# A change to a kernel

A Trainium2 kernel in Tile for eight cores. Each change is traced through the code before it is run; then its result is given, and at the end why.

## The inputs

From the reference program:

~~~python
D_MODEL = 1024
BATCH = 1
SEQ = 256
DEPTH = 2
CHUNK = 64
N_MIXERS = 2
NORM_EPS = 1e-6
ATTN_HEADS = 16
ATTN_KV_HEADS = 4
ATTN_HEAD_DIM = 64
ATTN_GROUP = ATTN_HEADS // ATTN_KV_HEADS
ATTN_WINDOW = 128
WINDOW_CHUNKS = ATTN_WINDOW // CHUNK
ROPE_THETA = 10000.0
ATTN_IN_DIM = (ATTN_HEADS + 2 * ATTN_KV_HEADS) * ATTN_HEAD_DIM
HGRN_HEADS = 8
HGRN_KEY_DIM = D_MODEL // HGRN_HEADS
HGRN_VAL_DIM = D_MODEL // HGRN_HEADS
HGRN_IN_DIM = 4 * D_MODEL
PEER_HEADS = 8
PEER_N_KEYS = 128
PEER_N_EXPERTS = PEER_N_KEYS * PEER_N_KEYS
PEER_TOPK = 16
PEER_QUERY_DIM = 256
PEER_HALF = PEER_QUERY_DIM // 2
PEER_BLOCK = 128
N_ATTN_LAYERS = (DEPTH + N_MIXERS - 1) // N_MIXERS
N_HGRN_LAYERS = DEPTH // N_MIXERS
kernel_name = "hybrid_swa_hgrn2_peer_trunk"
_drawn_inputs = setup_float32
def setup_float32(seed: int = 0) -> dict:
    key = jax.random.key(0)
    ks = jax.random.split(key, 16)
    f32 = jnp.float32
    nrm = lambda k, shape, scale: jax.random.normal(k, shape, f32) * scale
    return {
        'x': nrm(ks[0], (BATCH, SEQ, D_MODEL), 1.0),
        'mixer_norm': 1.0 + nrm(ks[1], (DEPTH, D_MODEL), 0.01),
        'attn_w_in': nrm(ks[2], (N_ATTN_LAYERS, D_MODEL, ATTN_IN_DIM), D_MODEL ** -0.5),
        'attn_sinks': nrm(ks[3], (N_ATTN_LAYERS, ATTN_HEADS), 0.5),
        'attn_w_out': nrm(ks[4], (N_ATTN_LAYERS, ATTN_HEADS * ATTN_HEAD_DIM, D_MODEL), (ATTN_HEADS * ATTN_HEAD_DIM) ** -0.5),
        'hgrn_w_in': nrm(ks[5], (N_HGRN_LAYERS, D_MODEL, HGRN_IN_DIM), D_MODEL ** -0.5),
        'hgrn_lb_raw': nrm(ks[6], (N_HGRN_LAYERS, HGRN_HEADS * HGRN_KEY_DIM), 0.5),
        'hgrn_out_norm': 1.0 + nrm(ks[7], (N_HGRN_LAYERS, HGRN_VAL_DIM), 0.01),
        'hgrn_w_out': nrm(ks[8], (N_HGRN_LAYERS, D_MODEL, D_MODEL), D_MODEL ** -0.5),
        'ffn_norm': 1.0 + nrm(ks[9], (DEPTH, D_MODEL), 0.01),
        'peer_w_q': nrm(ks[10], (DEPTH, D_MODEL, PEER_HEADS * PEER_QUERY_DIM), D_MODEL ** -0.5),
        'peer_sub_keys': nrm(ks[11], (DEPTH, PEER_HEADS, 2, PEER_N_KEYS, PEER_HALF), PEER_HALF ** -0.5),
        'peer_u': nrm(ks[12], (DEPTH, PEER_N_EXPERTS, D_MODEL), D_MODEL ** -0.5),
        'peer_v': nrm(ks[13], (DEPTH, PEER_N_EXPERTS, D_MODEL), D_MODEL ** -0.5),
        'final_norm': 1.0 + nrm(ks[14], (D_MODEL,), 0.01),
    }
def setup_float32(seed=0):
    import zlib
    import numpy as np
    out = dict(_drawn_inputs(seed))
    spreads = {}
    factors = {'mixer_norm': 6.552,
     'attn_sinks': 8.0,
     'hgrn_out_norm': 42.442,
     'ffn_norm': 25.16,
     'peer_sub_keys': 2.669,
     'peer_u': 2.932,
     'final_norm': 33.047}
    for name, (base, spread) in spreads.items():
        noise = np.random.default_rng([zlib.crc32(name.encode()), seed]).standard_normal(out[name].shape)
        drawn = base * np.exp(spread * noise) if base else spread * noise
        out[name] = __import__('jax').numpy.asarray(drawn.astype(out[name].dtype))
    for name, factor in factors.items():
        out[name] = (out[name] * factor).astype(out[name].dtype)
    return out
def setup_inputs():
    return {k: jnp.asarray(v).astype(jnp.bfloat16) for k, v in setup_float32(0).items()}
~~~

## The kernel

This version passes the check below. Parts that the changes do not touch are left out, as marked.

~~~python
import numpy as np
import ml_dtypes
from concourse import mybir
import concourse.bass as bass
BF = mybir.dt.bfloat16
F32 = mybir.dt.float32
U16 = mybir.dt.uint16
U32 = mybir.dt.uint32
AF = mybir.ActivationFunctionType
OP = mybir.AluOpType
# ... lines 11 to 16 stand in the diff
def _tables():
    p = np.arange(128)
    bf = ml_dtypes.bfloat16
    ident = np.eye(128)
    iota = np.broadcast_to(np.arange(128)[None, :], (128, 128))
    grid = np.broadcast_to(np.repeat(np.arange(16), 16)[None, :], (128, 256))
    stack = (p[:, None] % 32 == np.arange(32)[None, :]).astype(np.float64)
    blk = (p[:, None] // 32 == np.arange(4)[None, :]).astype(np.float64)
    ones = np.ones((128, 128))
    cb = np.concatenate([ident, iota, grid, stack, blk, ones], 1).astype(bf)
    pos = np.arange(256, dtype=np.float64)
    inv = 10000.0 ** (-np.arange(0, 64, 2, dtype=np.float64) / 64)
    ang = (pos.astype(np.float32)[:, None] * inv.astype(np.float32)[None, :]).astype(np.float64)
    cos = np.concatenate([np.cos(ang), np.cos(ang)], 1).reshape(2, 128, 64).transpose(1, 0, 2).reshape(128, 128)
    sin = np.concatenate([-np.sin(ang), np.sin(ang)], 1).reshape(2, 128, 64).transpose(1, 0, 2).reshape(128, 128)
    cf = np.concatenate([ident, cos, sin], 1).astype(np.float32)
    s = p[:, None]
    t = p[None, :]
    m = []
    for l in range(7):
# ... lines 37 to 52 stand in the diff
            n = cc.remote_dma_broadcast_einops(dst, src, remote_sem=recv, **kw)
            cc.wait_inc(recv, n, acquire=[dst])
    def a2a(dst, src):
        exchange(dst, src, rearrange="R p S f -> S p R f")
# ... lines 57 to 62 stand in the diff
    pt = es.enter_context(tc.psum_pool(name="pt", bufs=2))
    def bank(shape, dt=F32):
        return ps.tile(shape, dt, name="bank", tag="bank")
# ... lines 66 to 71 stand in the diff
    identb = cb[:, 0:128]
    iota = cb[:, 128:256]
    grid = cb[:, 256:512].rearrange("p (i k) -> p i k", i=16)
    stack = cb[:, 512:544]
    blk = cb[:, 544:548]
    onesb = cb[:, 548:676]
    identf = cf[:, 0:128]
# ... lines 79 to 84 stand in the diff
    kT = pp.tile([128, 2, 2, 128], BF, name="kT")
    iotaT = pp.tile([128, 128, 16], BF, name="iotaT")
    ap_ = ExitStack()
    at = ap_.enter_context(tc.sbuf_pool(name="at", bufs=1))
    xn_ = at.tile([128, 2, 1024], BF, name="xnat")
    w = at.tile([128, 8, 256], BF, name="w")
    sk = at.tile([128, 2], BF, name="sk")
    Y.dma_start(out=cb[:], in_=cb_d[:])
    xv = ins["x"][0].rearrange("(j p) d -> p j d", p=128)
    Y.dma_start(out=xn_[:, 0], in_=xv[:, 0])
    Y.dma_start(out=xn_[:, 1], in_=xv[:, 1])
    Y.dma_start(out=gr[0:16, :], in_=ins["mixer_norm"].rearrange("l (k p) -> (l k) p", p=128))
    Y.dma_start(out=gr[16:32, :], in_=ins["ffn_norm"].rearrange("l (k p) -> (l k) p", p=128))
    Y.dma_start(out=gr[32:40, :], in_=ins["final_norm"].rearrange("(k p) -> k p", p=128))
    Y.dma_start(out=gr[40:41, :], in_=ins["hgrn_out_norm"][:, :])
    wv_ = ins["attn_w_in"][0].rearrange("(k p) c -> p k c", p=128)
    kvh = pid // 2
    Y.dma_start(out=w[:, :, 0:128], in_=wv_[:, :, bass.ds(pid * 128, 128)])
    Y.dma_start(out=w[:, :, 128:192], in_=wv_[:, :, bass.ds(kvh * 64 + 1024, 64)])
    Y.dma_start(out=w[:, :, 192:256], in_=wv_[:, :, bass.ds(kvh * 64 + 1280, 64)])
    Y.dma_start(out=cf[:], in_=cf_d[:])
    Y.dma_start(out=sk[:], in_=ins["attn_sinks"][0:1, bass.ds(pid * 2, 2)].partition_broadcast(128))
    G.tensor_copy(iotaT[:], iota.unsqueeze(2).broadcast_to([128, 128, 16]))
    def gate(dst, ev):
        S.copy(dst, ev)
    def load_wq(l, ev=None):
        t = pp.tile([128, 8, 256], BF, name=f"wq{l}", tag="wq")
        if ev is not None:
            gate(t[0:1, 0, 0:1], ev)
        Y.dma_start(out=t[:], in_=ins["peer_w_q"][l].rearrange("(k p) c -> p k c", p=128)[:, :, bass.ds(pid * 256, 256)])
        return t
    def load_keys(l, ev=None):
        kn = pp.tile([128, 2, 128], BF, name="kn", tag="kn")
        if ev is not None:
            gate(kn[0:1, 0, 0:1], ev)
        Y.dma_start(out=kn[:], in_=ins["peer_sub_keys"][l, bass.ds(pid, 1)].rearrange("h c k d -> k (h c) d"))
        return kn
    def turn_keys(l, kn):
        b = pt.tile([128, 2, 128], BF, name="tb", tag="tb")
        for i in range(2):
            T.transpose(b[:, i], kn[:, i], identb)
        V.tensor_copy(kT[:, l], b[:])
    def load_wo(dst, w_, ev=None):
        wv = w_.rearrange("(k p) c -> p k c", p=128)
        for k in range(0, 8, 2):
# ... lines 130 to 159 stand in the diff
            vts[l][c] = t
    load_wo(wo, ins["attn_w_out"][0])
    gb = pt.tile([128, 41], BF, name="tb", tag="tb")
    T.transpose(gb[:], gr[:], identb[0:41, 0:41])
    V.tensor_copy(gT[:], gb[:])
    g_mix = [gT[:, 0:8], gT[:, 8:16]]
    g_ffn = [gT[:, 16:24], gT[:, 24:32]]
    g_fin = gT[:, 32:40]
    g_hg = gT[:, 40:41]
    xT = at.tile([128, 8, 256], BF, name="xT")
    for j in range(2):
        b = pt.tile([128, 8, 128], BF, name="tb", tag="tb")
        for k in range(8):
            T.transpose(b[:, k], xn_[:, j, k * 128 : (k + 1) * 128], identb)
        if j == 0:
            V.tensor_copy(xT[:, :, 0:128], b[:])
        else:
            S.copy(xT[:, :, 128:256], b[:])
# ... lines 178 to 180 left out
    for j in range(2):
        S.activation(sq[:], xn_[:, j], AF.Square, accum_out=ssq[:, j : j + 1])
    S.activation(rs[:], ssq[:], AF.Ln, scale=1.0 / 1024, bias=eps[:])
    S.activation(rs[:], rs[:], AF.Exp, scale=-0.5)
    whi = at.tile([128, 8, 256], BF, name="whi")
    wlo = at.tile([128, 8, 256], BF, name="wlo")
    for k in range(8):
        V.tensor_scalar(whi[:, k], w[:, k], g_mix[0][:, k : k + 1], None, OP.mult)
    for k in range(8):
        V.scalar_tensor_tensor(wlo[:, k], w[:, k], g_mix[0][:, k : k + 1], whi[:, k], OP.mult, OP.subtract)
    xo = pp.tile([128, 8, 32], BF, name="xo")
    V.tensor_copy(xo[:], xT[:, :, bass.ds(pid * 32, 32)])
    qkv = bank([128, 2, 256])
    for j in range(2):
        for k in range(8):
            for i, ww in enumerate((whi, wlo)):
                T.matmul(qkv[:, j], xT[:, k, j * 128 : (j + 1) * 128], ww[:, k], start=(k == 0 and i == 0), stop=(k == 7 and i == 1))
    cosr = at.tile([128, 2, 64], F32, name="cosr")
    sinr = at.tile([128, 2, 64], F32, name="sinr")
    rsb = rs[:].unsqueeze(2).broadcast_to([128, 2, 64])
    V.tensor_tensor(cosr[:], cosT, rsb, OP.mult)
    V.tensor_tensor(sinr[:], sinT, rsb, OP.mult)
# ... lines 203 to 206 left out
    V.tensor_tensor(A[:], qk4, cosr[:].unsqueeze(2).broadcast_to([128, 2, 3, 64]), OP.mult)
    for o, i in ((0, 32), (32, 0)):
        V.tensor_tensor(B[:, :, :, o : o + 32], qk4[:, :, :, i : i + 32], sinr[:, :, o : o + 32].unsqueeze(2).broadcast_to([128, 2, 3, 32]), OP.mult)
    V.tensor_tensor(C[:, :, 0:3], A[:], B[:], OP.add)
    G.tensor_tensor(C[:, :, 3], A[:, :, 2], B[:, :, 2], OP.add)
    v32 = at.tile([128, 2, 64], F32, name="v32")
    V.tensor_tensor(v32[:], qkv[:, :, 192:256], rsb, OP.mult)
    vw = at.tile([128, 2, 2, 2, 64], BF, name="vw")
    G.memset(vw[64:128, :, 1, 0, :], 0.0)
    G.tensor_copy(vw[:, 0, 0], v32[:])
    G.tensor_tensor(vw[:, 1, 0], v32[:], vw[:, 0, 0], OP.subtract)
    for i in range(2):
        G.tensor_copy(vw[0:64, i, 1], vw[0:64, i, 0])
        G.tensor_copy(vw[64:128, i, 1, 1], vw[64:128, i, 0, 0])
    TQ = bank([128, 2, 256])
    for j in range(2):
        for g in range(2):
            T.transpose(TQ[:, g, j * 128 : (j + 1) * 128], C[:, j, 2 * g : 2 * g + 2, :].rearrange("p h f -> p (h f)"), identf)
    qh = at.tile([128, 2, 256], BF, name="qh")
    ql = at.tile([128, 2, 256], BF, name="ql")
    S.copy(qh[:], TQ[:])
    V.tensor_tensor(ql[:], TQ[:], qh[:], OP.subtract)
    nsk = at.tile([128, 2], F32, name="nsk")
    V.tensor_scalar(nsk[:], sk[:], -1.0, None, OP.mult)
# ... lines 231 to 235 left out
    PT = bank([128, 4, 128])
    for hh in range(2):
        r = slice(64 * hh, 64 * hh + 64)
        sc = bank([128, 2, 128])
        V.memset(sc[0:64, 0, 64:128], NEG)
        for c in range(4):
            j, par = c // 2, c % 2
            o = slice(64 * par, 64 * par + 64)
            cs = slice(c * 64, c * 64 + 64)
            if par:
                pieces = [(slice(0, 128), slice((c - 1) * 64, (c + 1) * 64))]
            else:
                pieces = [(slice(0, 64), cs)]
                if c:
                    pieces.append((slice(64, 128), slice((c - 1) * 64, c * 64)))
            for oc, kc in pieces:
                for i, (a, b) in enumerate(((qh, qh), (qh, ql), (ql, qh))):
                    T.matmul(sc[o, j, oc], a[r, 0, cs], b[r, 1, kc], start=(i == 0), stop=(i == 2))
        V.tensor_reduce(mx[:, hh], sc[:], AX.X, OP.max)
        V.tensor_scalar(nm[:, hh], mx[:, hh], -0.125, nsk[:, hh : hh + 1], OP.mult, OP.min)
        V.tensor_scalar(se[:, hh], nm[:, hh], nsk[:, hh : hh + 1], None, OP.subtract)
        for j in range(2):
            S.activation(P[:, hh, j], sc[:, j], AF.Exp, scale=0.125, bias=nm[:, hh, j : j + 1], accum_out=den[:, hh, j : j + 1])
    S.activation(se[:], se[:], AF.Exp)
    V.tensor_tensor(den[:], den[:], se[:], OP.add)
    V.reciprocal(den[:], den[:])
    for hh in range(2):
        for j in range(2):
            V.tensor_scalar(P[:, hh, j], P[:, hh, j], den[:, hh, j : j + 1], None, OP.mult)
            T.transpose(PT[:, hh * 2 + j], P[:, hh, j], identf)
    ph = at.tile([128, 4, 128], BF, name="ph")
    pl = at.tile([128, 4, 128], BF, name="pl")
    S.copy(ph[:], PT[:])
    V.tensor_tensor(pl[:], PT[:], ph[:], OP.subtract)
    oT = bank([128, 256])
    for hh in range(2):
        for c in range(4):
            j, par = c // 2, c % 2
            vv = vw[:, :, 1 - par, j]
            src = slice(64 * par, 64 * par + 64)
            for i, (a, b) in enumerate(((0, ph), (0, pl), (1, ph))):
                T.matmul(oT[64 * hh : 64 * hh + 64, c * 64 : c * 64 + 64], vv[:, a], b[:, hh * 2 + j, src], start=(i == 0), stop=(i == 2))
    osb = at.tile([128, 8, 32], F32, name="osb")
    V.tensor_copy(osb[:], oT[:].rearrange("p (s t) -> p s t", s=8))
    orc = pp.tile([128, 8, 32], F32, name="orc")
    a2a(orc[:], osb[:])
# ... lines 282 to 288 stand in the diff
        if hi_lo:
            oh = pp.tile([128, 8, 2, 32], BF, name="oh")
            S.copy(oh[:, :, 0], rc)
            V.tensor_tensor(oh[:, :, 1], rc, oh[:, :, 0], OP.subtract)
            r = lambda k: oh[:, k].rearrange("p a t -> p (a t)")
        else:
            r = lambda k: rc[:, k]
        po = bank([128, 8, n * 32])
        for d in range(8):
            for k in range(8):
                T.matmul(po[:, d], wo_cur[0][:, k, d * 128 : (d + 1) * 128], r(k), start=(k == 0), stop=(k == 7))
        return po
    wo_cur = [wo]
    po = proj_out(orc[:], True)
    V.tensor_tensor(h[:], xo[:], po[:, :, 0:32], OP.add)
    V.tensor_tensor(h[:], h[:], po[:, :, 32:64], OP.add)
    def norm(pool, gain):
# ... lines 306 to 311 stand in the diff
        for k in range(8):
            T.matmul(ss[:], onesb, hs[:, k], start=(k == 0), stop=(k == 7))
        S.activation(rb[:], ss[:], AF.Ln, scale=1.0 / 1024, bias=eps[:])
        S.activation(rb[:], rb[:], AF.Exp, scale=-0.5)
# ... lines 316 to 326 stand in the diff
            xf = norm(pe, g_ffn[l])
            xb = pe.tile([128, 8, 32], BF, name="xb")
            S.copy(xb[:], xf[:])
            xa = pe.tile([128, 8, 256], BF, name="xa")
            parts = [xa]
            if l == 0:
                xlo = pe.tile([128, 8, 32], BF, name="xlo")
                V.tensor_tensor(xlo[:], xf[:], xb[:], OP.subtract)
                xl = pe.tile([128, 8, 256], BF, name="xl")
                parts.append(xl)
                with tc.collective(replica_groups=RG, shared_outs=[xa[:], xl[:]], sems=2) as cc:
                    ns = []
                    for sem, dst, src in zip(cc.sems, (xa, xl), (xb, xlo)):
                        ns.append(cc.remote_dma_broadcast_einops(dst[:], src[:].rearrange("p k t -> p (k t)"), remote_sem=sem, repeat="R p f -> S p R f"))
                    for sem, dst, n in zip(cc.sems, (xa, xl), ns):
# ... lines 342 to 347 stand in the diff
            q2 = pe.tile([128, 2, 2, 8, 16], BF, name="q2")
            qps = [bank([128, 256]) for _ in range(2)]
            for i, xx in enumerate(parts):
                xv_ = xx[:].rearrange("p r (k t) -> p r k t", k=8)
                for c in range(2):
                    for k in range(8):
                        T.matmul(qps[c][:], wqt[:, k, c * 128 : (c + 1) * 128], xv_[:, :, k], start=(i == 0 and k == 0), stop=(i == len(parts) - 1 and k == 7))
            for c in range(2):
                qv = qps[c][:].rearrange("p (r h t) -> p h r t", r=8, h=2)
                S.copy(q1[:, c], qv)
                if l == 0:
                    V.tensor_tensor(q2[:, c], qv, q1[:, c], OP.subtract)
            lists = []
            gds = []
            sv, si, ss_, Ls, lrs, cvs = {}, {}, {}, {}, {}, {}
            act = pe.tile([128, 8, 16, 32], BF, name="act")
            def scores(hf):
                sp = bank([128, 2, 128])
                qq = (q1, q2) if l == 0 else (q1,)
                for c in range(2):
                    for i, q in enumerate(qq):
# ... lines 369 to 422 stand in the diff
                    T.matmul(lp[:, q], am[:, hf, q], identb, start=True, stop=True)
                lsb = pe.tile([128, 8, 3, 16], BF, name="lsb", bufs=2)
                S.copy(lsb[:].rearrange("p r q t -> p q r t"), lp[:].rearrange("p q (r t) -> p q r t", r=8))
                lrs[hf] = pe.tile([128, 8, 48], BF, name="lr", bufs=2)
                a2a(lrs[hf][:], lsb[:].rearrange("p r q t -> p r (q t)"))
            def onehots(hf):
                lr = lrs[hf]
                lq = bank([128, 48])
                for r in range(8):
                    T.matmul(lq[:], identb, lr[:, r], start=(r == 0), stop=(r == 7))
                ls = pe.tile([128, 3, 16], BF, name="ls", bufs=2)
                V.tensor_copy(ls[:].rearrange("p q t -> p (q t)"), lq[:])
                bc_ = lambda q: ls[:, q].unsqueeze(1).broadcast_to([128, 128, 16])
                bt = pe.tile([128, 128, 16], BF, name="bt")
                a_ = pe.tile([128, 128, 16], BF, name="a_")
                V.tensor_tensor(a_[:], iotaT[:], bc_(1), OP.is_equal)
                V.tensor_tensor(a_[:], a_[:], bc_(0), OP.mult)
                V.tensor_tensor(bt[:], iotaT[:], bc_(2), OP.is_equal)
                return bt, a_
            def gates(hf, bt, a_):
                g = pe.tile([128, 8, 16, 16], BF, name="g")
                for t4 in range(0, 16, 4):
                    b = bank([128, 4, 128])
                    for i in range(4):
# ... lines 447 to 453 stand in the diff
                gd = pe.tile([128, 8, 16, 16], BF, name="gd", bufs=2)
                a2a(gd[:].rearrange("p r i t -> p r (i t)"), g[:].rearrange("p s i t -> p s (i t)"))
                return gd
            def acts(*units):
                for u in units:
                    e = 2 * u
                    b = bank([128, 2, 256])
                    for i in range(2):
                        for k in range(8):
                            T.matmul(b[:, i], uT[:, e + i, k], xr[:, :, k], start=(k == 0), stop=(k == 7))
                    S.activation(act[:, :, e : e + 2].rearrange("p r e t -> p e r t"), b[:].rearrange("p e (r t) -> p e r t", r=8), AF.Gelu)
            def gated(hf, gd):
                H = pe.tile([128, 8, 16, 16], BF, name="H", bufs=2)
                V.tensor_tensor(H[:].rearrange("p r i t -> p (r i) t"), gd[:].rearrange("p r i t -> p (r i) t"), act[:, :, :, hf * 16 : hf * 16 + 16].rearrange("p r i t -> p (r i) t"), OP.mult)
                pv = pe.tile([128, 8, 8, 16], BF, name="pv")
                return H, pv
            def down(dh, H, pv):
                b = bank([128, 4, 128])
                for d in range(4):
                    col = (dh * 4 + d) * 128
                    for e in range(16):
                        T.matmul(b[:, d], vt[e // 2][:, e % 2, col : col + 128], H[:, :, e, :], start=(e == 0), stop=(e == 15))
# ... lines 476 to 479 left out
                else:
                    S.copy(ov, iv)
            def send_out(pv):
                rv = pe.tile([128, 8, 128], BF, name="rv", bufs=2)
                a2a(rv[:], pv[:].rearrange("p s d t -> p s (d t)"))
                return rv
            def add_out(hf, rv):
                sm = bank([128, 8, 16])
                for r in range(8):
                    T.matmul(sm[:], identb, rv[:, r], start=(r == 0), stop=(r == 7))
                hv = h[:, :, hf * 16 : hf * 16 + 16]
                V.tensor_tensor(hv, hv, sm[:], OP.add)
# ... lines 492 to 508 stand in the diff
            hook("g0", gd0[0:1, 0, 0, 0:1])
            o1 = onehots(1)
            hook("lists1", lrs[1][0:1, 0, 0:1])
            down(0, H0, pv0)
            gd1 = gates(1, *o1)
            down(1, H0, pv0)
            rv0 = send_out(pv0)
            H1, pv1 = gated(1, gd1)
            hook("g1", gd1[0:1, 0, 0, 0:1])
# ... lines 518 to 522 left out
    nxt = {}
    def load_wh(qs, ev):
        for q in qs:
            gate(wh[0:1, 0, q, 0:1], ev)
            Y.dma_start(out=wh[:, :, q], in_=whv[:, :, q, bass.ds(pid * 128, 128)])
    def hook0(name, ev):
        if name == "gather":
            load_v(0, range(3, 8), ev)
        elif name == "lists0":
            load_wh((1, 0), ev)
        elif name == "lists1":
# ... lines 534 to 550 stand in the diff
        xb = hp.tile([128, 8, 32], BF, name="xb")
# ... lines 552 to 643 stand in the diff
        V.tensor_copy(yb[:], xf[:])
        yt = pt.tile([32, 8, 128], BF, name="tb", tag="tb")
        for k in range(8):
            T.transpose(yt[:, k], yb[:, k], identb)
        ys = fp.tile([32, 1024], BF, name="ys")
        V.tensor_copy(ys[:], yt[:].rearrange("p k d -> p (k d)"))
        ya = fp.tile([32, 8, 1024], BF, name="ya")
        gather(ya[:], ys[:])
        Y.dma_start(out=out[0].rearrange("(r t) d -> t r d", r=8), in_=ya[:])
    es.close()
~~~

## The check

Each version is built for the chip and then run in the instruction-level simulator with its race detector on. The run must end, and the outputs must be finite and agree with the reference within bounds. A version can fail by a data race, a semaphore race, a deadlock, NaN or inf, wrong values, a read of memory that it has not written, or a refusal by the build. The simulator fills memory that was never written with NaN and refuses most reads of bytes that still belong to an earlier tile. Tile gives a tile its slot at its first write; tiles of one tag take their slots in the order in which the code first writes them, while other ready work may be reordered; a deadlock over slots is found when the kernel is built.

## Change 1, to the kernel above

~~~diff
--- before.py
+++ after.py
@@ -11,6 +11,7 @@
 AX = mybir.AxisListType
 RG = [list(range(8))]
 NEG = -1.0e30
+LNEXP = "natural_log_exp_and_others"
 def input_shard_spec():
     e = ("core_a", "core_b", "hbm")
     return {"peer_u": (None, e, None), "peer_v": (None, e, None)}
@@ -37,16 +38,25 @@
         m.append(((s >> (l + 1)) == (t >> (l + 1))) & (((s >> l) & 1) == 0) & (((t >> l) & 1) == 1))
     m.append(s == t)
     cm = np.stack(m, 1).reshape(128, 8 * 128).astype(np.uint16)
-    return np.ascontiguousarray(cb), np.ascontiguousarray(cf), np.ascontiguousarray(cm)
+    d = []
+    for l in range(7):
+        n = 1 << l
+        same = (s >> (l + 1)) == (t >> (l + 1))
+        first = ((t >> l) & 1) == 0
+        mid = (t >> (l + 1) << (l + 1)) + n
+        d.append(same & np.where(first, (s > t) & (s < mid), (s >= mid) & (s <= t)))
+    cd = np.stack(d + [s > t, d[6], s <= t], 1).reshape(128, 10 * 128).astype(bf)
+    return np.ascontiguousarray(cb), np.ascontiguousarray(cf), np.ascontiguousarray(cm), np.ascontiguousarray(cd)
 def kernel(tc, ins, outs):
     nc = tc.nc
     out = outs[0]
     pid = nc.partition_id()
     V, S, G, T, Y = nc.vector, nc.scalar, nc.gpsimd, nc.tensor, nc.sync
-    cbn, cfn, cmn = _tables()
+    cbn, cfn, cmn, cdn = _tables()
     cb_d = nc.inline_tensor(cbn, name="tab_bf")
     cf_d = nc.inline_tensor(cfn, name="tab_f32")
     cm_d = nc.inline_tensor(cmn, name="tab_mask")
+    cd_d = nc.inline_tensor(cdn, name="tab_span")
     def exchange(dst, src, **kw):
         with tc.collective(replica_groups=RG, shared_outs=[dst], sems=1) as cc:
             (recv,) = cc.sems
@@ -57,6 +67,7 @@
     def gather(dst, src):
         exchange(dst, src, repeat="R p f -> S p R f")
     from contextlib import ExitStack
+    ENG = {mybir.EngineType.PE, mybir.EngineType.Activation, mybir.EngineType.DVE}
     es = ExitStack()
     pp = es.enter_context(tc.sbuf_pool(name="pp", bufs=1))
     ps = es.enter_context(tc.psum_pool(name="ps", bufs=6))
@@ -66,6 +77,7 @@
     cb = pp.tile([128, 676], BF, name="cb")
     cf = pp.tile([128, 384], F32, name="cf")
     cm = pp.tile([128, 8, 128], U16, name="cm")
+    cd = pp.tile([128, 10, 128], BF, name="cd")
     gr = pp.tile([41, 128], BF, name="gr")
     gT = pp.tile([128, 41], F32, name="gT")
     eps = pp.tile([128, 1], F32, name="eps")
@@ -79,6 +91,7 @@
     cosT = cf[:, 128:256].rearrange("p (j f) -> p j f", j=2)
     sinT = cf[:, 256:384].rearrange("p (j f) -> p j f", j=2)
     V.memset(eps[:], 1e-6)
+    S.preload_act_table_set(LNEXP)
     wo = pp.tile([128, 8, 1024], BF, name="wo0", tag="wo")
     wh = pp.tile([128, 8, 4, 128], BF, name="wh")
     h = pp.tile([128, 8, 32], F32, name="h")
@@ -130,30 +143,30 @@
             if ev is not None:
                 gate(dst[0:1, k, 0:1], ev)
             Y.dma_start(out=dst[:, k : k + 2], in_=wv[:, k : k + 2])
-    uTs = {}
+    uTs, raws = {}, {}
     def load_u(l, cs, ev=None):
-        if l not in uTs:
-            uTs[l] = pp.tile([128, 16, 8, 128], BF, name=f"uT{l}", tag="uT")
-        uT = uTs[l]
         uv = ins["peer_u"][l].rearrange("(e p) d -> p e d", p=128)
         for c in cs:
-            raw = pp.tile([128, 2, 1024], BF, name="raw", tag="raw", bufs=3)
+            raw = raws[l, c] = pp.tile([128, 2, 1024], BF, name="raw", tag="raw", bufs=4)
             if ev is not None:
                 gate(raw[0:1, 0, 0:1], ev)
             Y.dma_start(out=raw[:], in_=uv[:, 2 * c : 2 * c + 2])
-            for e in range(2):
-                b = pt.tile([128, 8, 128], BF, name="tb", tag="tb")
-                for i in range(8):
-                    T.transpose(b[:, i], raw[:, e, i * 128 : (i + 1) * 128], identb)
-                if e == 0:
-                    S.copy(uT[:, 2 * c + e], b[:])
-                else:
-                    V.tensor_copy(uT[:, 2 * c + e], b[:])
+    def turn_u(l, es):
+        if l not in uTs:
+            uTs[l] = pp.tile([128, 16, 8, 128], BF, name=f"uT{l}", tag="uT")
+        for e in es:
+            b = pt.tile([128, 8, 128], BF, name="tb", tag="tb")
+            for i in range(8):
+                T.transpose(b[:, i], raws[l, e // 2][:, e % 2, i * 128 : (i + 1) * 128], identb)
+            if e % 2 == 0:
+                S.copy(uTs[l][:, e], b[:])
+            else:
+                V.tensor_copy(uTs[l][:, e], b[:])
     vts = {0: {}, 1: {}}
     def load_v(l, cs, ev=None):
         vv = ins["peer_v"][l].rearrange("(e p) d -> p e d", p=128)
         for c in cs:
-            t = pp.tile([128, 2, 1024], BF, name=f"vt{l}{c}", tag="vt", bufs=12)
+            t = pp.tile([128, 2, 1024], BF, name=f"vt{l}{c}", tag="vt", bufs=11)
             if ev is not None:
                 gate(t[0:1, 0, 0:1], ev)
             Y.dma_start(out=t[:], in_=vv[:, 2 * c : 2 * c + 2])
@@ -282,7 +295,9 @@
     ap_.close()
     turn_keys(0, load_keys(0))
     wq0 = load_wq(0)
-    load_u(0, range(8))
+    for c in range(8):
+        load_u(0, [c])
+        turn_u(0, [2 * c, 2 * c + 1])
     load_v(0, range(0, 3), orc[0:1, 0, 0:1])
     def proj_out(rc, hi_lo):
         n = 2 if hi_lo else 1
@@ -306,6 +321,7 @@
         hs = pool.tile([128, 8, 32], BF, name="hs")
         hg = pool.tile([128, 8, 32], F32, name="hg")
         rb = pool.tile([128, 32], F32, name="rb")
+        S.preload_act_table_set(LNEXP)
         S.activation(hs[:], h[:], AF.Square)
         V.tensor_tensor(hg[:], h[:], gain.unsqueeze(2).broadcast_to([128, 8, 32]), OP.mult)
         ss = bank([128, 32])
@@ -316,11 +332,11 @@
         xf = pool.tile([128, 8, 32], F32, name="xf")
         V.tensor_tensor(xf[:], hg[:], rb[:].unsqueeze(1).broadcast_to([128, 8, 32]), OP.mult)
         return xf
-    def peer(l, wqt, hook):
-        with tc.manual_schedule(engines={mybir.EngineType.PE, mybir.EngineType.Activation, mybir.EngineType.DVE}):
-            peer_body(l, wqt, hook)
-    def peer_body(l, wqt, hook):
-        uT, vt = uTs[l], vts[l]
+    def peer(l, wqt, hook, pre=lambda: None):
+        with tc.manual_schedule(engines=ENG):
+            peer_body(l, wqt, hook, pre)
+    def peer_body(l, wqt, hook, pre=lambda: None):
+        vt = vts[l]
         with tc.sbuf_pool(name=f"pe{l}", bufs=1, reuse_waits="tile") as pe:
             am = pe.tile([128, 2, 3, 128], BF, name="am")
             V.memset(am[:], 0.0)
@@ -342,6 +358,8 @@
                         cc.wait_inc(sem, n, acquire=[dst[:]])
             else:
                 gather(xa[:], xb[:].rearrange("p k t -> p (k t)"))
+            pre()
+            uT = uTs[l]
             hook("gather", parts[-1][0:1, 0, 0:1])
             xr = xa[:].rearrange("p r (k t) -> p r k t", k=8)
             q1 = pe.tile([128, 2, 2, 8, 16], BF, name="q1")
@@ -369,54 +387,67 @@
                         T.matmul(sp[:, c], q[:, c, hf].rearrange("p r t -> p (r t)"), kT[:, l, c], start=(i == 0), stop=(i == len(qq) - 1))
                 ss_[hf] = pe.tile([128, 2, 128], F32, name="s", bufs=2)
                 S.copy(ss_[hf][:], sp[:])
+            def run(ops):
+                for f in ops:
+                    f()
+            def weave(a, b):
+                r = []
+                for i in range(max(len(a), len(b))):
+                    r += a[i : i + 1] + b[i : i + 1]
+                return r
             def top1(hf):
                 s = ss_[hf]
-                sv[hf] = pe.tile([128, 2, 16], F32, name="sv", bufs=2)
-                si[hf] = pe.tile([128, 2, 16], U16, name="si", bufs=2)
-                tmp = pe.tile([128, 128], F32, name="tmp", bufs=2)
-                for c in range(2):
-                    V.max(sv[hf][:, c, 0:8], s[:, c])
-                    V.match_replace(tmp[:], sv[hf][:, c, 0:8], s[:, c], -3.0e38)
-                    V.max(sv[hf][:, c, 8:16], tmp[:])
-                    V.max_index(si[hf][:, c, 0:8], sv[hf][:, c, 0:8], s[:, c])
-                    V.max_index(si[hf][:, c, 8:16], sv[hf][:, c, 8:16], tmp[:])
+                v = sv[hf] = pe.tile([128, 2, 16], F32, name="sv", bufs=2)
+                ix = si[hf] = pe.tile([128, 2, 16], U16, name="si", bufs=2)
+                tmp = pe.tile([128, 2, 128], F32, name="tmp", bufs=2)
+                cc = lambda f: [lambda c=c: f(c) for c in range(2)]
+                return (
+                    cc(lambda c: V.max(v[:, c, 0:8], s[:, c]))
+                    + cc(lambda c: V.match_replace(tmp[:, c], v[:, c, 0:8], s[:, c], -3.0e38))
+                    + cc(lambda c: V.max(v[:, c, 8:16], tmp[:, c]))
+                    + cc(lambda c: V.max_index(ix[:, c, 0:8], v[:, c, 0:8], s[:, c]))
+                    + cc(lambda c: V.max_index(ix[:, c, 8:16], v[:, c, 8:16], tmp[:, c]))
+                )
             def top2(hf):
-                sif = pe.tile([128, 2, 16], BF, name="sif", bufs=2)
-                V.tensor_copy(sif[:], si[hf][:])
                 v = sv[hf]
-                cand = pe.tile([128, 136], F32, name="cand", bufs=2)
-                V.tensor_scalar(cand[:, 0:16], v[:, 1], v[:, 0, 0:1], None, OP.add)
-                V.tensor_tensor(cand[:, 16:136].rearrange("p (a b) -> p a b", b=8), v[:, 0, 1:16].unsqueeze(2).broadcast_to([128, 15, 8]), v[:, 1, 0:8].unsqueeze(1).broadcast_to([128, 15, 8]), OP.add)
-                ctmp = pe.tile([128, 136], F32, name="ctmp", bufs=2)
-                cv = pe.tile([128, 16], F32, name="cv", bufs=2)
-                ci = pe.tile([128, 16], U16, name="ci", bufs=2)
-                ncv = pe.tile([128, 1], F32, name="ncv", bufs=2)
-                z = pe.tile([128, 1], F32, name="z", bufs=2)
-                L = pe.tile([128, 3, 16], F32, name="L", bufs=2)
-                V.max(cv[:, 0:8], cand[:])
-                V.tensor_scalar(ncv[:], cv[:, 0:1], -1.0, None, OP.mult)
-                V.match_replace(ctmp[:], cv[:, 0:8], cand[:], -3.0e38)
-                V.max(cv[:, 8:16], ctmp[:])
-                S.activation(L[:, 0], cv[:], AF.Exp, bias=ncv[:], accum_out=z[:])
-                V.max_index(ci[:, 0:8], cv[:, 0:8], cand[:])
-                V.max_index(ci[:, 8:16], cv[:, 8:16], ctmp[:])
-                ij = pe.tile([128, 2, 16], U16, name="ij", bufs=2)
-                ijb = pe.tile([128, 2, 16], BF, name="ijb", bufs=2)
-                jb = pe.tile([128, 2, 16], BF, name="jb", bufs=2)
-                V.tensor_scalar(ij[:, 0], ci[:], 3, None, OP.logical_shift_right)
-                V.tensor_scalar(ij[:, 1], ci[:], 7, None, OP.bitwise_and)
-                V.tensor_copy(jb[:], ij[:])
-                V.tensor_scalar(ijb[:, 0], jb[:, 0], -1.0, 0.0, OP.add, OP.max)
-                V.tensor_scalar(ijb[:, 1], jb[:, 0], 1.0, 8.0, OP.is_equal, OP.mult)
-                V.tensor_tensor(ijb[:, 1], ijb[:, 1], jb[:, 1], OP.add)
-                eq = pe.tile([128, 2, 16, 16], BF, name="eq")
-                V.tensor_tensor(eq[:], grid.unsqueeze(1).broadcast_to([128, 2, 16, 16]), ijb[:].unsqueeze(2).broadcast_to([128, 2, 16, 16]), OP.is_equal)
-                pr = pe.tile([128, 2, 16, 16], BF, name="pr")
-                V.tensor_tensor(pr[:], eq[:], sif[:].unsqueeze(3).broadcast_to([128, 2, 16, 16]), OP.mult)
-                V.tensor_reduce(L[:, 1:3], pr[:].rearrange("p c i k -> p c k i"), AX.X, OP.add)
-                V.reciprocal(z[:], z[:])
-                V.tensor_scalar(L[:, 0], L[:, 0], z[:], None, OP.mult)
-                V.tensor_copy(am[:, hf, :, bass.ds(pid * 16, 16)], L[:])
+                t = lambda shape, dt, name, bufs=2: pe.tile(shape, dt, name=name, bufs=bufs)
+                sif = t([128, 2, 16], BF, "sif")
+                cand = t([128, 136], F32, "cand")
+                ctmp = t([128, 136], F32, "ctmp")
+                cv = t([128, 16], F32, "cv")
+                ci = t([128, 16], U16, "ci")
+                ncv = t([128, 1], F32, "ncv")
+                z = t([128, 1], F32, "z")
+                L = t([128, 3, 16], F32, "L")
+                ij = t([128, 2, 16], U16, "ij")
+                ijb = t([128, 2, 16], BF, "ijb")
+                jb = t([128, 2, 16], BF, "jb")
+                eq = t([128, 2, 16, 16], BF, "eq", 1)
+                pr = t([128, 2, 16, 16], BF, "pr", 1)
+                return [
+                    lambda: V.tensor_scalar(cand[:, 0:16], v[:, 1], v[:, 0, 0:1], None, OP.add),
+                    lambda: V.tensor_tensor(cand[:, 16:136].rearrange("p (a b) -> p a b", b=8), v[:, 0, 1:16].unsqueeze(2).broadcast_to([128, 15, 8]), v[:, 1, 0:8].unsqueeze(1).broadcast_to([128, 15, 8]), OP.add),
+                    lambda: V.max(cv[:, 0:8], cand[:]),
+                    lambda: V.match_replace(ctmp[:], cv[:, 0:8], cand[:], -3.0e38),
+                    lambda: V.tensor_scalar(ncv[:], cv[:, 0:1], -1.0, None, OP.mult),
+                    lambda: V.max(cv[:, 8:16], ctmp[:]),
+                    lambda: V.max_index(ci[:, 0:8], cv[:, 0:8], cand[:]),
+                    lambda: S.activation(L[:, 0], cv[:], AF.Exp, bias=ncv[:], accum_out=z[:]),
+                    lambda: V.max_index(ci[:, 8:16], cv[:, 8:16], ctmp[:]),
+                    lambda: V.tensor_copy(sif[:], si[hf][:]),
+                    lambda: V.tensor_scalar(ij[:, 0], ci[:], 3, None, OP.logical_shift_right),
+                    lambda: V.tensor_scalar(ij[:, 1], ci[:], 7, None, OP.bitwise_and),
+                    lambda: V.tensor_copy(jb[:], ij[:]),
+                    lambda: V.tensor_scalar(ijb[:, 0], jb[:, 0], -1.0, 0.0, OP.add, OP.max),
+                    lambda: V.tensor_scalar(ijb[:, 1], jb[:, 0], 1.0, 8.0, OP.is_equal, OP.mult),
+                    lambda: V.tensor_tensor(ijb[:, 1], ijb[:, 1], jb[:, 1], OP.add),
+                    lambda: V.tensor_tensor(eq[:], grid.unsqueeze(1).broadcast_to([128, 2, 16, 16]), ijb[:].unsqueeze(2).broadcast_to([128, 2, 16, 16]), OP.is_equal),
+                    lambda: V.tensor_tensor(pr[:], eq[:], sif[:].unsqueeze(3).broadcast_to([128, 2, 16, 16]), OP.mult),
+                    lambda: V.reciprocal(z[:], z[:]),
+                    lambda: V.tensor_reduce(L[:, 1:3], pr[:].rearrange("p c i k -> p c k i"), AX.X, OP.add),
+                    lambda: V.tensor_scalar(L[:, 0], L[:, 0], z[:], None, OP.mult),
+                    lambda: V.tensor_copy(am[:, hf, :, bass.ds(pid * 16, 16)], L[:]),
+                ]
             def send_lists(hf):
                 lp = bank([128, 3, 128])
                 for q in range(3):
@@ -447,7 +478,7 @@
                         T.matmul(b[:, i], bt[:, :, t4 + i], a_[:, :, t4 + i], start=True, stop=True)
                     ov = g[:].rearrange("p s i t -> p (s i) t")[:, :, t4 : t4 + 4]
                     iv = b[:].rearrange("p t i -> p i t")
-                    if t4 % 8 == 0:
+                    if t4 % 8 == 0 or hf == 0:
                         S.copy(ov, iv)
                     else:
                         V.tensor_copy(ov, iv)
@@ -492,17 +523,19 @@
             scores(0)
             scores(1)
             acts(0, 1)
-            top1(0)
-            top2(0)
+            run(top1(0))
+            run(weave(top2(0), top1(1)))
             acts(2, 3)
             send_lists(0)
-            top1(1)
+            t2 = top2(1)
             acts(4)
+            run(t2[:10])
             o0 = onehots(0)
             hook("lists0", lrs[0][0:1, 0, 0:1])
             acts(5, 6)
+            run(t2[10:16])
             gd0 = gates(0, *o0)
-            top2(1)
+            run(t2[16:])
             acts(7)
             send_lists(1)
             H0, pv0 = gated(0, gd0)
@@ -534,17 +567,21 @@
             load_wh((3, 2), ev)
             gate(cm[0:1, 0, 0:1], ev)
             Y.dma_start(out=cm[:], in_=cm_d[:].rearrange("p (l t) -> p l t", l=8))
+            gate(cd[0:1, 0, 0:1], ev)
+            Y.dma_start(out=cd[:], in_=cd_d[:].rearrange("p (l t) -> p l t", l=10))
         elif name == "g0":
             nxt["wo"] = pp.tile([128, 8, 1024], BF, name="wo1", tag="wo")
             load_wo(nxt["wo"], ins["hgrn_w_out"][0], ev)
         elif name == "g1":
-            load_v(1, range(0, 4), ev)
+            load_v(1, range(0, 3), ev)
+            load_u(1, range(0, 4), ev)
             nxt["kn"] = load_keys(1, ev)
             nxt["wq"] = load_wq(1, ev)
     peer(0, wq0, hook0)
     wo1 = nxt["wo"]
     wq1 = nxt["wq"]
-    turn_keys(1, nxt["kn"])
+    ms = ExitStack()
+    ms.enter_context(tc.manual_schedule(engines=ENG))
     orc2 = pp.tile([128, 8, 32], BF, name="orc2")
     with tc.sbuf_pool(name="hg", bufs=1, reuse_waits="tile") as hp:
         xf = norm(hp, g_mix[1])
@@ -552,92 +589,132 @@
         V.tensor_copy(xb[:], xf[:])
         xa = hp.tile([128, 8, 256], BF, name="xa")
         gather(xa[:], xb[:].rearrange("p k t -> p (k t)"))
+        Sm = hp.tile([128, 2, 128], BF, name="Sm")
+        V.memset(Sm[:], 0.0)
+        turn_keys(1, nxt["kn"])
+        turn_u(1, range(0, 4))
         xr = xa[:].rearrange("p r (k t) -> p r k t", k=8)
-        load_u(1, range(0, 8), xa[0:1, 0, 0:1])
-        load_v(1, range(4, 8), xa[0:1, 0, 0:1])
-        fq = bank([128, 2, 256])
-        gp = bank([128, 2, 256])
-        for dst, q in ((fq[:, 0], 1), (fq[:, 1], 0), (gp[:, 0], 3), (gp[:, 1], 2)):
+        pf, pq, pi, pg = [bank([128, 256]) for _ in range(4)]
+        for dst, q in ((pf, 1), (pq, 0), (pi, 2), (pg, 3)):
             for k in range(8):
-                T.matmul(dst, wh[:, k, q], xr[:, :, k], start=(k == 0), stop=(k == 7))
-        vT = hp.tile([128, 256], BF, name="vT")
-        S.copy(vT[:], gp[:, 1])
+                T.matmul(dst[:], wh[:, k, q], xr[:, :, k], start=(k == 0), stop=(k == 7))
+        ev = xa[0:1, 0, 0:1]
+        load_u(1, range(4, 8), ev)
+        load_v(1, range(3, 8), ev)
+        f32t = lambda name: hp.tile([128, 256], F32, name=name)
+        bft = lambda name: hp.tile([128, 256], BF, name=name)
+        def absv(dst, src):
+            S.activation(dst[:], src[:], AF.Abs)
+        def softplus(dst, src):
+            S.activation(dst[:], src[:], AF.Exp, scale=-1.0)
+            S.activation(dst[:], dst[:], AF.Ln, bias=1.0)
+        def logsig(dst, x, sp_):
+            V.scalar_tensor_tensor(dst[:], x[:], 0.0, sp_[:], OP.min, OP.subtract)
+        af, lf = f32t("af"), f32t("lf")
+        absv(af, pf)
+        softplus(af, af)
+        logsig(lf, pf, af)
+        lh = hp.tile([128, 2, 256], BF, name="lh")
+        V.tensor_copy(lh[:, 0], lf[:])
+        V.tensor_tensor(lh[:, 1], lf[:], lh[:, 0], OP.subtract)
+        lt = pt.tile([128, 2, 2, 128], BF, name="tb", tag="tb")
+        for i in range(2):
+            for j in range(2):
+                T.transpose(lt[:, i, j], lh[:, i, j * 128 : (j + 1) * 128], identb)
+        lT = hp.tile([128, 2, 2, 128], BF, name="lT")
+        V.tensor_copy(lT[:], lt[:])
+        aq, lq = f32t("aq"), f32t("lq")
+        absv(aq, pq)
+        softplus(aq, aq)
+        logsig(lq, pq, aq)
+        kk = f32t("kk")
+        V.tensor_tensor(kk[:], lf[:], pf[:], OP.subtract)
+        kb, qb = bft("kb"), bft("qb")
+        S.activation(lq[:], lq[:], AF.Exp)
+        S.activation(kb[:], kk[:], AF.Exp)
+        V.tensor_tensor(qb[:], pq[:], lq[:], OP.mult)
+        vT = bft("vT")
+        E = hp.tile([128, 8, 256], BF, name="E")
+        zq = hp.tile([128, 8, 256], BF, name="zq")
+        zk = hp.tile([128, 8, 256], BF, name="zk")
+        S7 = hp.tile([128, 128], BF, name="S7")
+        def span(a):
+            b = bank([128, 2, 2, 128])
+            for j in range(2):
+                m = cd[:, 8:10] if a == 3 and j == 1 else cd[:, 2 * a : 2 * a + 2]
+                for i in range(2):
+                    T.matmul(b[:, :, j], lT[:, i, j], m, start=(i == 0), stop=(i == 1))
+            S.activation(E[:, 2 * a : 2 * a + 2].rearrange("p l t -> p (l t)"), b[:].rearrange("p l j t -> p (l j t)"), AF.Exp)
+        def scaled(a):
+            for z, w_ in ((zk, kb), (zq, qb)):
+                V.tensor_tensor(z[:, 2 * a : 2 * a + 2], E[:, 2 * a : 2 * a + 2], w_[:].unsqueeze(1).broadcast_to([128, 2, 256]), OP.mult)
+        def pairs(a):
+            b = bank([128, 2, 2, 128])
+            for i in range(2):
+                l = 2 * a + i
+                lhs = zk[:, l] if l < 7 else kb[:]
+                rhs = zq[:, l] if l < 7 else qb[:]
+                for j in range(2):
+                    js = slice(j * 128, (j + 1) * 128)
+                    T.matmul(b[:, i, j], lhs[:, js], rhs[:, js], start=True, stop=True)
+            return b
+        def take(a, b):
+            for i in range(2):
+                V.copy_predicated(Sm[:], cm[:, 2 * a + i].unsqueeze(1).broadcast_to([128, 2, 128]), b[:, i])
+        span(3)
+        span(2)
+        S.copy(vT[:], pi[:])
+        scaled(3)
+        span(1)
+        b3 = pairs(3)
+        b7 = bank([128, 128])
+        T.matmul(b7[:], zk[:, 7, 0:128], zq[:, 7, 128:256], start=True, stop=True)
+        scaled(2)
+        take(3, b3)
+        span(0)
+        b2 = pairs(2)
+        S.copy(S7[:], b7[:])
         vp = pt.tile([128, 2, 128], BF, name="tb", tag="tb")
         for j in range(2):
             T.transpose(vp[:, j], vT[:, j * 128 : (j + 1) * 128], identb)
+        scaled(1)
+        take(2, b2)
+        b1 = pairs(1)
         vb = hp.tile([128, 2, 128], BF, name="vb")
-        V.tensor_copy(vb[:], vp[:])
-        ex = hp.tile([128, 3, 256], F32, name="ex")
-        ls = hp.tile([128, 3, 256], F32, name="ls")
-        S.activation(ex[:, 0:2], fq[:], AF.Abs)
-        S.activation(ex[:, 2], gp[:, 0], AF.Abs)
-        S.activation(ex[:], ex[:], AF.Exp, scale=-1.0)
-        S.activation(ex[:], ex[:], AF.Ln, bias=1.0)
-        V.scalar_tensor_tensor(ls[:, 0:2], fq[:], 0.0, ex[:, 0:2], OP.min, OP.subtract)
-        V.scalar_tensor_tensor(ls[:, 2], gp[:, 0], 0.0, ex[:, 2], OP.min, OP.subtract)
-        one = hp.tile([128, 256], F32, name="one")
-        G.memset(one[:], 1.0)
-        bc = hp.tile([128, 256], F32, name="bc")
-        V.tensor_tensor_scan(bc[:], one[:], ls[:, 0], 0.0, OP.mult, OP.add)
-        kk = hp.tile([128, 256], F32, name="kk")
-        kb = hp.tile([128, 256], BF, name="kb")
-        qb = hp.tile([128, 256], BF, name="qb")
-        sgg = hp.tile([128, 256], F32, name="sgg")
-        V.tensor_tensor(kk[:], ls[:, 0], fq[:, 0], OP.subtract)
-        S.activation(kb[:], kk[:], AF.Exp)
-        S.activation(ls[:, 1:3], ls[:, 1:3], AF.Exp)
-        V.tensor_tensor(qb[:], fq[:, 1], ls[:, 1], OP.mult)
-        V.scalar_tensor_tensor(sgg[:], gp[:, 0], g_hg, ls[:, 2], OP.mult, OP.mult)
-        D = hp.tile([128, 8, 256], F32, name="D")
-        for l in range(8):
-            n = 1 << l
-            bv = bc[:].rearrange("p (b w) -> p b w", w=2 * n)
-            dv = D[:, l].rearrange("p (b w) -> p b w", w=2 * n)
-            eng = V if l % 2 else G
-            mid = bv[:, :, n - 1 : n].broadcast_to([128, 128 // n, n])
-            eng.tensor_tensor(dv[:, :, 0:n], mid, bv[:, :, 0:n], OP.subtract)
-            eng.tensor_tensor(dv[:, :, n:], bv[:, :, n:], mid, OP.subtract)
-        E = hp.tile([128, 8, 256], BF, name="E")
-        S.activation(E[:], D[:], AF.Exp)
-        zq = hp.tile([128, 8, 256], BF, name="zq")
-        zk = hp.tile([128, 8, 256], BF, name="zk")
-        V.tensor_tensor(zq[:], E[:], qb[:].unsqueeze(1).broadcast_to([128, 8, 256]), OP.mult)
-        V.tensor_tensor(zk[:], E[:], kb[:].unsqueeze(1).broadcast_to([128, 8, 256]), OP.mult)
-        Sm = hp.tile([128, 2, 128], BF, name="Sm")
-        S7 = hp.tile([128, 128], BF, name="S7")
-        G.memset(Sm[:], 0.0)
-        for l in range(0, 8, 2):
-            b = bank([128, 2, 2, 128])
-            for i in range(2):
-                lhs = zk[:, l + i] if l + i < 7 else kb[:]
-                rhs = zq[:, l + i] if l + i < 7 else qb[:]
-                for j in range(2):
-                    js = slice(j * 128, (j + 1) * 128)
-                    T.matmul(b[:, i, j], lhs[:, js], rhs[:, js], start=True, stop=True)
-                V.copy_predicated(Sm[:], cm[:, l + i].unsqueeze(1).broadcast_to([128, 2, 128]), b[:, i])
-        b7 = bank([128, 128])
-        T.matmul(b7[:], zk[:, 7, 0:128], zq[:, 7, 128:256], start=True, stop=True)
-        S.copy(S7[:], b7[:])
+        S.copy(vb[:], vp[:])
+        ag, lg = f32t("ag"), f32t("lg")
+        absv(ag, pg)
+        softplus(ag, ag)
+        scaled(0)
+        take(1, b1)
+        b0 = pairs(0)
+        logsig(lg, pg, ag)
+        S.activation(lg[:], lg[:], AF.Exp)
+        take(0, b0)
         o = bank([128, 256])
-        T.matmul(o[:, 0:128], vb[:, 0], Sm[:, 0], start=True, stop=True)
         T.matmul(o[:, 128:256], vb[:, 0], S7[:], start=True, stop=False)
         T.matmul(o[:, 128:256], vb[:, 1], Sm[:, 1], start=False, stop=True)
-        os_ = hp.tile([128, 256], BF, name="os_")
+        T.matmul(o[:, 0:128], vb[:, 0], Sm[:, 0], start=True, stop=True)
+        os_ = bft("os_")
         S.activation(os_[:], o[:], AF.Square)
+        sgg = f32t("sgg")
+        V.scalar_tensor_tensor(sgg[:], pg[:], g_hg, lg[:], OP.mult, OP.mult)
+        og = f32t("og")
+        V.tensor_tensor(og[:], o[:], sgg[:], OP.mult)
         ss = bank([128, 256])
         T.matmul(ss[:], onesb, os_[:], start=True, stop=True)
-        rb = hp.tile([128, 256], F32, name="rb2")
+        rb = f32t("rb2")
         S.activation(rb[:], ss[:], AF.Ln, scale=1.0 / 128, bias=eps[:])
         S.activation(rb[:], rb[:], AF.Exp, scale=-0.5)
-        og = hp.tile([128, 256], F32, name="og")
-        V.tensor_tensor(og[:], o[:], sgg[:], OP.mult)
         ob = hp.tile([128, 8, 32], BF, name="ob")
         V.tensor_tensor(ob[:].rearrange("p s t -> p (s t)"), og[:], rb[:], OP.mult)
         a2a(orc2[:], ob[:])
+        turn_u(1, range(4, 8))
     wo_cur[0] = wo1
     po = proj_out(orc2[:], False)
     V.tensor_tensor(h[:], h[:], po[:], OP.add)
-    peer(1, wq1, lambda name, ev: None)
+    ms.close()
+    peer(1, wq1, lambda name, ev: None, pre=lambda: turn_u(1, range(8, 16)))
     with tc.sbuf_pool(name="fin", bufs=1, reuse_waits="tile") as fp:
         xf = norm(fp, g_fin)
         yb = fp.tile([128, 8, 32], BF, name="yb")
~~~

### Trace

1. Hunks in diff order.
 - `LNEXP` constant; `_tables` gains `cd`, 10 masks of 128x128 in bf16, with `cd_d`.
 - `ENG`; tile `cd` [128,10,128] BF; `S.preload_act_table_set(LNEXP)` twice.
 - `load_u` is split from `turn_u`; `raw` goes from 3 to 4 slots, `vt` from 12 to 11.
 - The layer 0 load becomes a load/turn loop; `peer` gains `pre`.
 - `top1`/`top2` become lists of lambdas, woven; `tmp` becomes [128,2,128].
 - `gates` copies on S when `hf == 0`.
 - Hook `lists1` loads `cd`; hook `g1` loads `vt` 0..2 and `raw` 0..3 of layer 1.
 - The HGRN stage now sits inside `manual_schedule(engines=ENG)` and is rewritten with matmul spans over `cd`; the turning of layer 1 is spread over three places.

2. `cd` contents. The stack is d[0..6], `s > t` (index 7), `d[6]` (8), `s <= t` (9). `span(3)` takes 6:8 for j=0 and 8:10 for j=1. For j=0 level 7 sums lf over s > t up to 127, the distance to the midpoint; for j=1 it sums s <= t, the distance from it. For l=0, t=0: mid=1, s>0 and s<1 is empty, so 0; t=1: s>=1 and s<=1 gives lf[1]. The old form gave bc[0]-bc[0]=0 and bc[1]-bc[0]=lf[1]. Equal.

3. Operands of `span`. `lT[:, i, j]` has s on partitions and channels on the free axis; `m` is [128,2,128], 256 moving columns, and `b` is 512 fp32, one bank. Is the group at j=0 harmed by `start` at j=1? The Trainium skill says `first_mm` clears bits and not data, and j=0 has ended both its matmuls by then. No harm. In `o`, the pair on 128:256 finishes before the start on 0:128; the new order is sound for the same reason.

4. First writers of `cd` and `cm`. Hook `lists1` in peer 0 gates and loads both before the HGRN stage reads them. `Sm` is set by `V.memset` before `take`. `E`, `zq`, `zk` at level pair a are written by `span(a)` and `scaled(a)` before `pairs(a)`. Level 7 of `zk` and `zq` comes from `scaled(3)` before `b7`. All written under the names read.

5. `top1`/`top2` split. `run(weave(top2(0), top1(1)))`: `top2(0)` reads `sv[0]` after `run(top1(0))`; `top1(1)` sets `sv[1]`, `si[1]` when called. `t2 = top2(1)` follows, so `v` is found. Slices [:10], [10:16], [16:] cover 22 entries. `eq` has one slot; its second first-write is entry 16 of `t2`, after `pr` of half 0 read the first. In the weave, top1 has 10 entries, top2 has 22, and each list keeps its own order. Closes.

6. `vt` slots: layer 0 uses 8, hook `g1` adds 3, total 11. The next, `load_v(1, range(3, 8))`, needs five slots of layer 0, whose last readers are `down` in peer 0, ahead of the HGRN code. Closes.

7. `uT` has one slot. `uT1` is first written by `turn_u(1, range(0, 4))`, after the layer 0 `acts`, its readers. Closes.

8. PSUM `bank`, six slots, in the HGRN stage. pf, pq, pi, pg take four; `span(3)` and `span(2)` make six. `span(1)` can take pf's (last read by `kk`, issued earlier); `b3` can take pq's (read by `qb`, earlier); `b7` can take pi's, freed by `S.copy(vT[:], pi[:])` ahead of it. `span(0)`, `b2`, `b1`, `b0` follow released span and pair banks; pg is held until `sgg`. No cycle here.

9. `raw` slots, layer 0: `load_u(0, [c])` then `turn_u(0, [2c, 2c+1])` uses and frees each in turn, so all eight tiles end free before layer 1. Hook `g1` runs `load_u(1, range(0, 4), ev)`: raw 0,1,2,3 occupy all four slots.

10. Then `turn_u(1, range(0, 4))`. Its argument is e, and the tile is `raws[l, e // 2]`: e=0,1 read raw 0; e=2,3 read raw 1. So only two tiles are finished, and raw 2 and raw 3 still await readers.

11. Next, `load_u(1, range(4, 8), ev)` makes raw 4, 5, 6, 7. Each is first written by `gate(raw[0:1, 0, 0:1], ev)`, which is `S.copy`, on the scalar engine.
 - raw 4 needs raw 0's slot: freed by transposes e=0,1, earlier in program order.
 - raw 5 needs raw 1's slot: freed by e=2,3, earlier.
 - raw 6 needs raw 2's slot: freed by transposes e=4,5.
 - raw 7 needs raw 3's slot: freed by e=6,7.

12. Where do e=4..7 stand? `turn_u(1, range(4, 8))` is the last line of the `with` block, after `a2a(orc2[:], ob[:])`. No slot remains for raw 6 until those transposes have run.

13. Can the scheduler put them ahead of the gate, or other scalar work past it? `ms.enter_context(tc.manual_schedule(engines=ENG))` is open from before `norm` until `ms.close()`, with `ENG` holding PE, Activation and DVE. Taken as its name and use suggest, those engines follow the written order. So the gate of raw 6 stands on ACT ahead of `absv(af, pf)`, `softplus`, the `span` exponentials and everything later on ACT.

14. Follow PE to e=4. Ahead of it stand the transposes of `lh` into `lt`. `lh` comes from `lf`, which needs `af`, written by `S.activation(..., AF.Abs)`. That instruction stands behind the gate of raw 6. PE therefore stops at `T.transpose(lt...)` and never reaches e=4. The cycle is: gate raw 6 -> release of raw 2 -> transposes e=4,5 -> (PE order) transposes of `lh` -> `lf` -> `absv` -> (ACT order) gate raw 6.

15. Does any other slot come free? `tag="raw", bufs=4` is shared only by `load_u` calls in the printed lines; layer 0's eight are gone and layer 1's four hold everything. Five of the eight layer 1 tiles would already need a release; raw 6 needs a third, and only two come. Before the change all of layer 1 was turned chunk by chunk inside `load_u`, with the HGRN stage outside `manual_schedule`, so no such cycle could form.

16. Correction to step 15's count: the fifth tile, raw 4, needs the first release, raw 5 the second, raw 6 the third; the conclusion stands. The later half, `pre=lambda: turn_u(1, range(8, 16))`, reads raw 4..7 and is never reached.

17. Engine rules for the new instructions. `logsig` reads one PSUM operand and one SBUF; `kk`, `qb`, `og` and `sgg` likewise, within the Trainium skill's limit of one PSUM tensor input on VectorE. The S copies in `gates` read PSUM, which is allowed. `preload_act_table_set` is a builder call whose checks the printed lines do not show. SBUF growth from `cd`, `raw` and `tmp`, less `vt`, is small.

18. Weighing: the arithmetic and PSUM bookkeeping close. The one fault is the third `raw` tile requested on an in-order ACT queue while its slot's release stands later on an in-order PE queue behind work that needs ACT. It does not depend on timing, and slot deadlocks are found when the kernel is built. The remaining doubt is the exact ordering strength of `manual_schedule`. Forecast: a deadlock over slots of tag `raw`.

Verdict before the run: it deadlocks (chance of passing: 13 in 100).

### Result

The version deadlocked.

~~~text
concourse.bass_interp.DeadlockException: Deadlock detected!
Tile raw_1560 (needed by I-1561, InstTensorCopy from kernel.py::122) is waiting for a slot of tag 'raw' (without tag= or offset=, a tile's tag is its name) of pool 'pp' (bufs=4); all of that tag's slots are held by raw_1268, raw_1271, raw_1554, raw_1557.
If the tiles on a line above must be live at the same time, raise bufs= for their tag or give some of them another tag.
Core 0, ins I-1562, InstDMACopy from kernel.py::153 deadlocked waiting for instruction I-1561, InstTensorCopy from kernel.py::122 to complete in instruction I-1562
Core 0, ins I-1564, InstTensorCopy from kernel.py::122 deadlocked waiting for instruction I-1561, InstTensorCopy from kernel.py::122 to start in instruction I-1564
Core 0, ins I-1565, InstDMACopy from kernel.py::153 deadlocked waiting for instruction I-1564, InstTensorCopy from kernel.py::122 to complete in instruction I-1565
Core 0, ins I-1567, InstTensorCopy from kernel.py::122 deadlocked waiting for instruction I-1564, InstTensorCopy from kernel.py::122 to start in instruction I-1567
Core 0, ins I-1568, InstDMACopy from kernel.py::172 deadlocked waiting for instruction I-1567, InstTensorCopy from kernel.py::122 to complete in instruction I-1568
Core 0, ins I-1571, InstDMACopy from kernel.py::172 deadlocked waiting for instruction I-1570, InstTensorCopy from kernel.py::122 to complete in instruction I-1571
Core 0, ins I-1573, InstTensorCopy from kernel.py::122 deadlocked waiting for in
~~~

## Trying a fix

Steps 10 to 14 found it: raw_1560, needed by gate I-1561, is chunk 6; raw_1554 and raw_1557 are chunks 4 and 5, raw_1268 and raw_1271 the unturned chunks 2 and 3. Chunks 6 and 7 must be requested after `turn_u(1, range(4, 8))`.

~~~diff
--- before.py
+++ after.py
@@ -600,5 +600,5 @@
                 T.matmul(dst[:], wh[:, k, q], xr[:, :, k], start=(k == 0), stop=(k == 7))
         ev = xa[0:1, 0, 0:1]
-        load_u(1, range(4, 8), ev)
+        load_u(1, range(4, 6), ev)
         load_v(1, range(3, 8), ev)
         f32t = lambda name: hp.tile([128, 256], F32, name=name)
@@ -711,4 +711,5 @@
         a2a(orc2[:], ob[:])
         turn_u(1, range(4, 8))
+        load_u(1, range(6, 8), ev)
     wo_cur[0] = wo1
     po = proj_out(orc2[:], False)
~~~

Chunks 4 and 5 take the slots of chunks 0 and 1; chunks 6 and 7 take those of 2 and 3, whose transposes now stand earlier on PE. The gates still read `xa` inside its pool, and `pre` turns chunks 4 to 7 only afterwards. Four slots suffice and space is unchanged. The remaining risk is a fault in the rewritten HGRN stage that the deadlock hid; its masks, banks and `vt` count close on recount. Chance of passing: 84 in 100.

The patched version passed the check.

The run confirms that the patch cures the deadlock and that no second fault was hidden behind it, for the check only, as the patched version was not run on a chip. It gives up the early load of chunks 6 and 7 during the HGRN stage. "must be requested after `turn_u(1, range(4, 8))`" is too strong: it is enough that e=4 and 5 are turned before chunk 6, and e=6 and 7 before chunk 7. Neither hunk ran alone.

## Why change 1 failed

The deciding rule, from the slot rule stated in the check, is that a tile gets its slot at its first write and, where all slots of its tag are held, only once an earlier tile of the tag releases one. That release must not itself wait for the first write, whether through data, through the written order on an engine or through the order of another tag's tiles. Here it did, by the cycle of step 14. Before the change each chunk was turned inside `load_u`, right after its load, and the HGRN stage stood outside `manual_schedule`.

On a chip. The build stops while the instructions are being ordered, so no program exists and nothing reaches a chip.

The trace in hindsight. The forecast was right, and steps 10 to 14 decided it. Step 15 is false in "Five of the eight layer 1 tiles would already need a release": chunks 0 to 3 fit the four slots, so four tiles, 4 to 7, need one. Step 16 counts the releases for chunks 4, 5 and 6 correctly. Step 13 rested on a guess, "as its name and use suggest"; the message's line on I-1567, which waits for I-1564 to start, bears it out for the scalar engine, not for PE. The cycle does not need the guess for PE: the tiles of tag `tb` are first written in code order, so the tile of e=4 comes after `lt`, which needs `absv(af, pf)`. Step 17 left `preload_act_table_set` open; the pass of the patched version shows that the build accepts it. That pass also agrees with step 8, which found no cycle over PSUM slots.

To carry over. When loading and consuming are split in an ordered schedule, count the tag's slots in tile units (here two values of e per `raw` tile) and check that every release a gate needs comes from work that does not wait for that gate, through data, engine order or the order of a tag's tiles.
